# A change to a kernel

A Trainium2 kernel in raw Bass. Each change is traced through the code before it is run; then its result is given, and at the end why.

## The inputs

From the reference program:

~~~python
D_MODEL = 1024
BATCH = 1
SEQ = 256
DEPTH = 1
HG_HEADS = 4
HG_DK = 128
HG_DV = 128
HG_KEY_WIDTH = HG_HEADS * HG_DK
HG_WIDTH = HG_HEADS * HG_DV
HG_CHUNK = 64
MB_HEADS = 8
MB_DH = 64
MB_WIDTH = MB_HEADS * MB_DH
MB_BLOCK = 256
MB_TOPK = 3
MB_QCHUNK = 16
REL_BUCKETS = 32
REL_MAX_DIST = 128
N_GROUPS = 4
EXPERTS_PER_GROUP = 8
N_EXPERTS = N_GROUPS * EXPERTS_PER_GROUP
TOP_K = 2
EXPERT_HIDDEN = 512
MOE_BLOCK = 128
DN_ALPHA = (2.0 * DEPTH) ** 0.25
DN_BETA = (8.0 * DEPTH) ** -0.25
NORM_EPS = 1e-5
IN_SIZES = (HG_KEY_WIDTH, HG_KEY_WIDTH, HG_WIDTH, HG_WIDTH, MB_WIDTH, MB_WIDTH, MB_WIDTH, D_MODEL, D_MODEL)
IN_COLS = sum(IN_SIZES)
DEPTH_2 = 2
FOX_HEADS = 8
FOX_HEAD_DIM = 64
DIFF_HEADS = 4
DIFF_HEAD_DIM = 64
DIFF_V_DIM = 2 * DIFF_HEAD_DIM
FOX_WIDTH = FOX_HEADS * FOX_HEAD_DIM
DIFF_WIDTH = DIFF_HEADS * DIFF_V_DIM
MIX_WIDTH = FOX_WIDTH + DIFF_WIDTH
D_FF = 2816
Q_BLOCK = 128
ROPE_THETA = 10000.0
FFN_RES_WEIGHT = 0.5
IN_COLS_2 = int(sum(IN_SPLITS))
def setup_inputs(seed=0):
    out = dict(first_inputs(seed))
    for name, value in second_inputs(seed + 1).items():
        if name != "x":
            out[name + "_2"] = value
    return out
def setup_inputs(seed=0):
    import zlib
    import numpy as np
    out = dict(_drawn_inputs(seed))
    spreads = {}
    factors = {'lb_logits': 3.875,
     'hg_norm_g': 2.798,
     'rel_bias': 3.114,
     'b_group': 4.058,
     'b_expert': 4.35,
     'ffn1_norm_2': 4.287,
     'lambda_q1_2': 4.528,
     'diff_subln_2': 17.005,
     'ffn2_norm_2': 5.815,
     'final_norm_2': 7.493,
     'mix_norm_2': 2.973,
     'lambda_q2_2': 3.714,
     'lambda_k2_2': 3.305}
    for name, (base, spread) in spreads.items():
        noise = np.random.default_rng([zlib.crc32(name.encode()), seed]).standard_normal(out[name].shape)
        drawn = base * np.exp(spread * noise) if base else spread * noise
        out[name] = __import__('jax').numpy.asarray(drawn.astype(out[name].dtype))
    for name, factor in factors.items():
        out[name] = (out[name] * factor).astype(out[name].dtype)
    return out
~~~

## The kernel

This version passes the check below. Parts that the changes do not touch are left out, as marked.

~~~python
import math
from contextlib import ExitStack
import numpy as np
import concourse.bass as bass
from concourse import mybir
F32 = mybir.dt.float32
F32R = mybir.dt.float32r
I32 = mybir.dt.int32
ALU = mybir.AluOpType
ACT = mybir.ActivationFunctionType
AX = mybir.AxisListType
P = 128
T = 256
# ... lines 14 to 21 left out
BUCKETS = 32
# ... lines 23 to 30 left out
CHUNKS = D_FF // P
# ... lines 32 to 66 left out
CONSTS = {"ident": P, "ones": P, "tri": P, "tri_strict": P, "band": SUB * SUB,
# ... lines 68 to 121 left out
def program(nc, x_in, first_w, moe_w, layer_w, consts_in, late_in, iota_in, params_in, rows_in, b_v_in, out):
    ctx = ExitStack()
    with ctx:
# ... lines 125 to 145 left out
        consts = sb("consts", [P, c_n])
# ... lines 147 to 170 left out
        area, hi_front, _, lo_front, hi_back, lo_back, _, h_hi, h_lo, hid_hi, hid_lo = overlaid(
# ... lines 172 to 218 left out
        ps = [ctx.enter_context(nc.psum_tensor(f"bank{i}", [P, 512], F32)) for i in range(8)]
# ... lines 220 to 249 left out
        def const(name, parts=P):
            at, n = c_at[name]
            return consts[0:parts, at:at + n]
# ... lines 253 to 268 left out
        def lam_init(layer, i):
            at = c_at["lam_init"][0] + 2 * layer + i
            return consts[:, at:at + 1]
        def halves(bank):
            return ps[bank][:, :].rearrange("p (a t) -> p a t", a=2)
        MIXED_BANKS = (2, 3, 1, 0)
        GATE_BANKS = ((0, 1, 2, 3), MIXED_BANKS)
        PROJECT_BANKS = (0, 1, 6, 0, 1, 0, 1, 0, 1, 0, 1, 0)
# ... lines 277 to 313 left out
        ones, ident = const("ones"), const("ident")
# ... lines 315 to 318 left out
        def _(sp):
# ... lines 320 to 324 left out
            for n in range(FIRST_SLOTS):
                if n == 1:
# ... lines 327 to 329 left out
                    sp.dma_start(consts[:], consts_in).then_inc(S("tables_loaded"), 16)
# ... lines 331 to 374 left out
                sp.wait_ge(S("h_made"), 2 * p + 2)
                sp.dma_start(out[:, pair, :], h_t[:, pair, :]).then_inc(S("stored"), 16)
            sp.wait_ge(S("stored"), 16 * PAIRS)
        @block.gpsimd
        def _(pool):
            own = Chain(pool, S("pool_own"))
            pool.memset(h_t[:], 0.0).then_inc(S("band_p_zero"), 1)
            own(pool.memset(bias_row[:, T:2 * T], NEG))
            pool.wait_ge(S("bias_row_ready"), 1)
            pool.dma_start(scratch, bias_row).then_inc(S("bias_stored"), 16)
            pool.wait_ge(S("bias_stored"), 16)
            rows_of = MB_HEADS * 2 * T
            pool.dma_start(copies, bass.AP(tensor=scratch.tensor, offset=0, ap=[[0, P], [1, rows_of]]))\
                .then_inc(S("bias_copied"), 16)
            pool.wait_ge(S("bias_copied"), 16)
            src = bass.AP(tensor=copies.tensor, offset=P - 1, ap=[[rows_of - 1, P], [2 * T, MB_HEADS], [1, LOCAL]])
            pool.dma_start(bias, src).then_inc(S("bias_loaded"), 16)
            def attention():
                for n in range(MB_HEADS // 2):
                    pool.wait_ge(S("recip_ready"), n + 1)
                    for unit in range(2 * (n % 2), 2 * (n % 2) + 2):
                        for j in range(TT):
                            p = seen[:, unit, SEEN[j]]
                            m = pool.tensor_scalar(p, p, small[:, unit, 3, j:j + 1], None, ALU.mult)
                    m.then_inc(S("probs_ready"), 1)
            def normalised(layer, n):
                pool.wait_ge(S("pair_recip_ready"), 8 * layer + n + 1)
                first = 2 * (n % 2)
                for unit in (first, first + 1):
                    for j in range(TT):
                        p, r = seen[:, unit, SEEN[j]], small[:, unit, 3, j:j + 1]
                        m = pool.tensor_scalar(p, p, r, None, ALU.mult)
                    if n < 4 and unit == first:
                        own.mark(m)
                if n < 4:
                    own(m)
                    a, b = seen[:, first, :], seen[:, first + 1, :]
                    m = pool.tensor_tensor(b, b, a, ALU.add)
                m.then_inc(S("pair_probs_ready"), 1)
            def squares_folded(value):
                for i in range(2):
                    pool.wait_ge(S("sq_ready"), PAIRS * (1 + value) + 2 * i + 2)
                    a, b = sq[:, 4 * i:4 * i + 2, :], sq[:, 4 * i + 2:4 * i + 4, :]
                    pool.tensor_tensor(a, a, b, ALU.add).then_inc(S("sq_folded"), 1)
            def front_folded(n):
                pool.wait_ge(S("x_updates"), PAIRS * (n - 1) + 2)
                pool.tensor_tensor(h_t[:, 0:2, :], x_t[:, 0:2, :], x_t[:, 2:4, :], ALU.add)\
                    .then_inc(S("front_folded"), 1)
            def scaled(layer, f):
                for c in range(CHUNKS):
                    n = CHUNKS * (2 * layer + f) + c
                    pool.wait_ge(S("silu_done"), n + 1)
                    sg = gated[:, n % 2, :]
                    pool.tensor_tensor(sg, sg, stat[:, 3, :], ALU.mult).then_inc(S("silu_scaled"), 1)
            attention()
            front_folded(1)
            pool.wait_ge(S("wide_done"), PAIRS)
            pool.dma_start(iota, iota_in).then_inc(S("iota_loaded"), 16)
            pool.wait_ge(S("sum_ready"), 2)
            pool.memset(y, 0.0)
            pool.memset(share_t, 0.0).then_inc(S("combine_zero"), 1)
            front_folded(2)
            pool.wait_ge(S("x_updates"), 2 * PAIRS)
            pool.dma_start(three["late"], late_in).then_inc(S("late_loaded"), 16)
            for layer in range(LAYERS):
                squares_folded(3 * layer + 1)
                scaled(layer, 0)
                squares_folded(3 * layer + 2)
                for n in range(PAIRED):
                    normalised(layer, n)
                squares_folded(3 * layer + 3)
                scaled(layer, 1)
        @block.tensor
        def _(pe):
            def half(bank, i, parts=P):
                return ps[bank][0:parts, i * T:(i + 1) * T]
            def spread_factor(bank, n):
                pe.wait_ge(S("factor_ready"), n + 1)
                for j in range(TT):
                    m = pe.matmul(ps[bank][:, T + j * P:T + (j + 1) * P], r_tok[:, j:j + 1].to_broadcast([P, P]), ident,
# ... lines 455 to 464 stand in the diff
                        last = pe.matmul(ps[1][:, j:j + 1], sq[:, b, j * P:(j + 1) * P], ones[:, 0:1],
# ... lines 466 to 471 stand in the diff
                return pe.matmul(out_ap, a_lo, b_hi, start=False, stop=stop, **flags)
            def score(n):
                if n == 0:
                    pe.wait_ge(S("proj_read"), 8)
                else:
                    pe.wait_ge(S("score_read"), n)
                for j in range(TT):
                    for unit in range(2):
                        rows_of = slice(DH * unit, DH * (unit + 1))
                        last = pe.matmul(ps[2 + unit][:, SEEN[j]], mq[rows_of, n, j * P:(j + 1) * P],
                                         mk[rows_of, n, 0:(j + 1) * P], start=True, stop=True)
                last.then_inc(S("score_done"), 1)
            def turn(n):
                pe.wait_ge(S("probs_ready"), n + 1)
                if n:
                    pe.wait_ge(S("turned_copied"), n)
                for unit in range(2):
                    for i in range(3):
                        last = pe.transpose(ps[6 + unit][:, i * P:(i + 1) * P],
                                            seen[:, 2 * (n % 2) + unit, i * P:(i + 1) * P], ident)
                last.then_inc(S("turned"), 1)
            def values(n):
                pe.wait_ge(S("turned_copied"), n + 1)
                if n:
                    pe.wait_ge(S("o_copied"), n)
                else:
                    pe.wait_ge(S("bias_row_ready"), 1)
                    pe.wait_ge(S("proj_read"), 11)
                for i in range(TT):
                    for unit in range(2):
                        at = 512 + (2 * n + unit) * DH
                        last = pe.matmul(ps[5][DH * unit:DH * (unit + 1), i * P:T], vtok[:, i, at:at + DH],
                                         seen_t[:, unit, i * T:(i + 1) * T - i * P], start=i == 0, stop=i == TT - 1,
                                         skip_group_check=True)
                last.then_inc(S("o_ready"), 1)
            pe.wait_ge(S("x_loaded"), 16)
            def diagonal(d):
                pe.wait_ge(S("band_p_ready"), d + 1)
                for h in range(HG_HEADS):
                    last = pe.matmul(ps[4][WIN * h:WIN * (h + 1), 0:T], const("one_row")[:, WIN - 1 - d:2 * WIN - 1 - d],
                                     band_p[:, d % 2, h, :], start=d == 0, stop=d == SUB - 1)
                last.then_inc(S("band_done"), 1)
            def turn_band():
                pe.wait_ge(S("band_rows_ready"), 1)
                for j in range(TT):
                    last = pe.transpose(ps[4][:, j * P:(j + 1) * P], band_rows[:, j * P:(j + 1) * P], ident)
                last.then_inc(S("band_turned"), 1)
            def level(m):
                pe.wait_ge(S("level_ready"), m + 1)
                if m == 0:
                    pe.wait_ge(S("score_read"), PAIRS)
                elif m == 2:
                    pe.wait_ge(S("turned_copied"), PAIRS)
                n = SUB << m
                for h in range(HG_HEADS):
                    if m == 3:
                        last = pe.matmul(ps[7][:, h * P:(h + 1) * P], k_hg[:, h, 0:P], q_hg[:, h, P:T],
                                         start=True, stop=True)
                    for j in range(TT if m < 3 else 0):
                        late_t = q_hg[:, h, j * P:(j + 1) * P].rearrange("p (c two l) -> p c two l", two=2, l=n)[:, :, 1, :]
                        at = (2 * h + j) * (P // 2)
                        last = pe.matmul(ps[(2, 3, 6)[m]][:, at:at + P // 2].rearrange("p (c l) -> p c l", l=n),
                                         k_hg[:, h, j * P:(j + 1) * P], late_t, start=True, stop=True)
                last.then_inc(S("level_done"), 1)
            def hg_out():
                pe.wait_ge(S("hg_scores_ready"), 1)
                pe.wait_ge(S("proj_read"), 13)
                pe.wait_ge(S("o_copied"), PAIRS)
                for h in range(HG_HEADS):
                    bank = 4 + h // 2
                    pe.matmul(half(bank, h % 2), vtok[:, 0, h * P:(h + 1) * P], hg_scores[:, h, 0:2, :],
                              start=True, stop=False, skip_group_check=True)
                    last = pe.matmul(ps[bank][:, h % 2 * T + P:(h % 2 + 1) * T], vtok[:, 1, h * P:(h + 1) * P],
                                     hg_scores[:, h, 2, :], start=False, stop=True, skip_group_check=True)
                last.then_inc(S("hg_o_ready"), 1)
            def hg_sums():
                pe.wait_ge(S("hg_sq_ready"), 1)
                for n in range(HG_HEADS * TT):
                    last = pe.matmul(ps[3][:, n:n + 1], sq[:, n // 2, n % 2 * P:(n % 2 + 1) * P], ones[:, 0:1],
                                     start=True, stop=True)
                last.then_inc(S("hg_sum_ready"), 1)
            def hg_factors():
                pe.wait_ge(S("factor_ready"), 1)
                for n in range(HG_HEADS * TT):
                    last = pe.matmul(ps[6 + n // 4][:, n % 4 * P:(n % 4 + 1) * P],
                                     diff_stat[:, n:n + 1].to_broadcast([P, P]), ident, start=True, stop=True)
# ... lines 558 to 614 left out
                        m.then_inc(S("proj_done"), 1)
                    if k % 4 == 3:
                        quarter(u, 2 * side + k // 4)
            def value_block(u, i):
                n, v = V_FIRST + i, V_ORDER[i]
                pe.wait_ge(S("lo_a_ready"), n)
                for j in range(TT):
                    tokens = slice(j * P, (j + 1) * P)
                    pe.matmul(half(unit_bank(u), j), ones[0:1, :], b_v[:, v * VCOLS:(v + 1) * VCOLS],
                              start=True, stop=False)
                    for k in range(KB):
                        cols = slice(k * VCOLS, (k + 1) * VCOLS)
                        m = product(half(unit_bank(u), j), wide_hi(k)[:, tokens], wide_lo(k)[:, tokens],
                                    first_hi(n)[:, cols], first_lo(n)[:, cols], False, k == KB - 1)
                        if j == TT - 1 and k == KB - 1:
                            m.then_inc(S("slot_used"), 1)
                        if k % 4 == 3:
                            quarter(u, 2 * j + k // 4)
            units = projection_units()
            for u, (what, i) in enumerate(units):
                if u == 1:
                    pe.wait_ge(S("h_ready"), KB)
                if u == 2:
                    pe.wait_ge(S("params_loaded"), 16)
                    pe.wait_ge(S("tables_loaded"), 3 * 16)
                    pe.matmul(half(5, 0, 8), param("rel", 0, 8, BUCKETS), const("bucket", BUCKETS),
                              start=True, stop=True).then_inc(S("bias_row_done"), 1)
                earlier = [w for w in range(u) if unit_bank(w) == unit_bank(u)]
                if earlier:
                    pe.wait_ge(S("proj_read"), earlier[-1] + 1)
                if what == "v":
                    value_block(u, i)
                else:
                    for side in range(2):
                        column_block(u, side, i + side, half(unit_bank(u), side))
            def ab_side(j, side):
                n = AB_AT + j // 3
                for k in range(4):
                    at = (j % 3 * KB + side * 4 + k) * P
                    m = product(half(j % 4, side), first_hi(n)[:, at:at + P], first_lo(n)[:, at:at + P],
                                ab_hi(4 * side + k), ab_lo(4 * side + k), k == 0, k == 3)
                return m
            pe.wait_ge(S("proj_read"), FIRST_UNITS)
            pe.wait_ge(S("lo_a_ready"), AB_AT)
            pe.wait_ge(S("h_ready"), KB + PAIRS)
            for j in range(3):
                ab_side(j, 1)
            pe.wait_ge(S("h_ready"), KB + PAIRS + 2)
            for j in range(3):
                ab_side(j, 0).then_inc(S("ab_done"), 1)
            for j in range(3, KB):
                if j % 3 == 0:
                    pe.wait_ge(S("lo_a_ready"), AB_AT + j // 3)
                if j >= 4:
                    pe.wait_ge(S("mixed_ready"), j - 3)
                ab_side(j, 0)
                ab_side(j, 1).then_inc(S("ab_done"), 1)
            def out_block(j, k):
                i = OUT_AT + j * KB
                n, at = AB_AT + i // PER_SLOT, (i % PER_SLOT + k) * P
                return product(half(4 + j // 2, j % 2), first_hi(n)[:, at:at + P], first_lo(n)[:, at:at + P],
                               wide_hi(k), wide_lo(k), k == 0 and j % 2 == 0, k == KB - 1, skip_group_check=True)
            for k in range(KB - 1):
                pe.wait_ge(S("h_ready"), FIRST_H - KB + k + 1)
                out_block(0, k)
            pe.wait_ge(S("lo_a_ready"), AB_AT + 3)
            for k in range(KB - 1):
                out_block(1, k)
            pe.wait_ge(S("h_ready"), FIRST_H)
            out_block(0, KB - 1).then_inc(S("slot_used"), 1)
            out_block(1, KB - 1).then_inc(S("wide_done"), 1)
            for j in range(2, KB):
                if j == 4:
                    pe.wait_ge(S("lo_a_ready"), AB_AT + 4)
                elif j == 7:
                    pe.wait_ge(S("lo_a_ready"), AB_AT + 5)
                for k in range(KB):
                    last = out_block(j, k)
                if j % 2:
                    last.then_inc(S("wide_done"), 1)
# ... lines 695 to 700 stand in the diff
                    if j == 0 and k % 2 == 0:
                        pe.wait_ge(S("router_in"), k // 2 + 1)
                    at = ROUTER_AT + k * ROUTED
                    pe.matmul(out_ap, x_t[:, k, j * P:(j + 1) * P], first_raw(FIRST_SLOTS - 1)[:, at:at + ROUTED],
                              start=k == 0, stop=False)
                last = pe.matmul(out_ap, ones[0:1, :], row("b_router", 0, ROUTED), start=False, stop=True)
            last.then_inc(S("logits_done"), 1)
            for j in range(TT):
                for k in range(KB):
# ... lines 710 to 715 stand in the diff
            pe.matmul(ps[3][:, 0:EXPERTS], strict, assigned[:, 0, :], start=True, stop=True)
            pe.matmul(ps[3][:, EXPERTS:2 * EXPERTS], ones, assigned[:, 0, :], start=True, stop=False)
            pe.matmul(ps[3][:, EXPERTS:2 * EXPERTS], strict, assigned[:, 1, :], start=False, stop=True)
# ... lines 719 to 724 stand in the diff
                      start=True, stop=True)
            pe.matmul(ps[2][:, 192:192 + EXPERTS], counts_t[:, P:2 * P], few, start=True, stop=True)\
                .then_inc(S("starts_done"), 1)
            x_tok = vtok
            def combine(start, told=None):
                for side in range(2):
                    for g in range(GROUP):
                        rows_of = slice(WIN * g, WIN * (g + 1))
                        m = pe.matmul(half(4 + g, side), y[rows_of, side, :], share_t[rows_of, :],
                                      start=start and side == 0, stop=True, skip_group_check=True)
                        if told and side:
                            m.then_inc(S(told), 1)
            def expert_weights(n0, at, turn):
                m = n0 + at // SLOT
                if at % SLOT < D:
                    pe.wait_ge(moe_full[m], moe_fills(m) + 16 + 16 * turn)
                    settled(pe)
                return moe_slot(m)[:, at % SLOT:at % SLOT + D]
            pe.wait_ge(S("x_tok_ready"), 1)
            pe.wait_ge(S("combine_zero"), 1)
            combine(True)
            pe.wait_ge(S("meta_ready"), 1)
            def expert(turn, held):
                packed = pe.value_load(meta[0:1, bass.ds(EXPERT_SETS * turn + held, 1)], min_val=1,
                                       max_val=16 * (EXPERTS + ASSIGNED // WIN) + WINDOWS)
                before, passes = packed // 16, packed % 16
                n0 = EXPERT_SLOTS * held
                with pe.Fori(0, passes) as w:
                    pe.wait_ge(S("select_ready"), before + w + 1)
                    settled(pe)
                    for j in range(TT):
                        for g in range(GROUP):
                            m = pe.matmul(ps[2][WIN * g:WIN * (g + 1), 0:T], pick[:, j, :],
                                          x_tok[:, j, T * g:T * (g + 1)], start=j == 0, stop=j == TT - 1)
                    m.then_inc(S("picked_done"), 1)
                    pe.wait_ge(S("y_ready"), before + w + 1)
                    pe.wait_ge(S("share_t_ready"), before + w + 1)
                    settled(pe)
                    combine(False)
                    pe.wait_ge(S("picked_ready"), before + w + 1)
                    settled(pe)
                    for side in range(2):
                        m = pe.transpose(ps[1][:, P * (1 + side):P * (2 + side)], picked[:, side, :], ident)
                    m.then_inc(S("picked_turned"), 1)
                    for j in range(TT):
                        m = pe.transpose(ps[2][:, T + j * P:T + (j + 1) * P], share[:, j, :], ident)
                    m.then_inc(S("share_turned"), 1)
                    pe.wait_ge(S("picked_t_ready"), before + w + 1)
                    settled(pe)
                    for k in range(KB):
                        weights = expert_weights(n0, k * D, turn)
                        tokens = picked_t[:, k % 2, k // 2 * WIN:(k // 2 + 1) * WIN]
                        for g in range(GROUP):
                            m = pe.matmul(ps[0][WIN * g:WIN * (g + 1), 0:T], tokens, weights[:, T * g:T * (g + 1)],
                                          start=k == 0, stop=k == KB - 1)
                        if k == 2:
                            m.then_inc(S("expert_slot0_used"), 1)
                        elif k == 5:
                            m.then_inc(S("expert_slot1_used"), 1)
                    m.then_inc(S("up_done"), 1)
                    pe.wait_ge(S("hid_ready"), before + w + 1)
                    settled(pe)
                    pe.transpose(ps[1][:, 0:P], two["hid"], ident).then_inc(S("hid_turned"), 1)
                    pe.wait_ge(S("hid_t_ready"), before + w + 1)
                    settled(pe)
                    for k in range(4):
                        weights = expert_weights(n0, (KB + k) * D, turn)
                        tokens = two["hid_t"][:, k * WIN:(k + 1) * WIN]
                        for g in range(GROUP):
                            m = pe.matmul(ps[3][WIN * g:WIN * (g + 1), 0:T], tokens, weights[:, T * g:T * (g + 1)],
                                          start=k == 0, stop=k == 3)
                        if k == 0:
                            m.then_inc(S("expert_slot2_used"), 1)
                    m.then_inc(S("down_done"), 1)
            with pe.Fori(0, ROUNDS) as turn:
                for held in range(EXPERT_SETS):
                    expert(turn, held)
            for held in range(LAST_EXPERTS):
                expert(ROUNDS, held)
# ... lines 804 to 809 stand in the diff
            def weight_product(out_ap, q, at, b_hi, b_lo, start, stop, **flags):
                return product(out_ap, hi_of(q)[:, at:at + P], lo_of(q)[:, at:at + P], b_hi, b_lo,
                               start, stop, **flags)
            def block_ready(value, k):
                pe.wait_ge(S("h_ready"), FIRST_H + KB * (value - 1) + k + 1)
            def swiglu(layer, f):
                at = LAYER_SLOTS * layer + FFN2_AT * f
                first_chunk = CHUNKS * (2 * layer + f)
                value = 3 * layer + 1 + 2 * f
                def gate_up(c):
                    q, bank = at + c, GATE_BANKS[f][c % 4]
                    pe.wait_ge(S("lo_a_ready"), FIRST_SPLIT + q + 1)
                    if c >= 4:
                        pe.wait_ge(S("hid_made"), first_chunk + c - 3)
                    order = [(side, k) for side in range(2) for k in range(KB)]
                    for side, k in sorted(order, key=lambda n: n[1]) if c == 0 else order:
                        if c == 0 and side == 0:
                            block_ready(value, k)
                        if c == 1 and side == 1 and k == 0:
                            norm_sum(value)
                        m = weight_product(half(bank, side), q, (side * KB + k) * P, h_hi[:, k, :], h_lo[:, k, :],
                                           start=side == k == 0, stop=k == KB - 1, skip_group_check=True)
                    m.then_inc(S("a_used"), 1)
                def down(c):
                    q, n = at + c, first_chunk + c
                    pe.wait_ge(S("lo_b_ready"), ffn_slots(q))
                    pe.wait_ge(S("hid_made"), n + 1)
                    for j in range(KB):
                        m = weight_product(half(4 + j // 2, j % 2), q, (2 * KB + j) * P, hid_hi[:, n % 3, :],
                                           hid_lo[:, n % 3, :], start=c == 0 and j % 2 == 0, stop=c == CHUNKS - 1,
                                           skip_group_check=True)
                        if c == CHUNKS - 1 and j % 2:
                            m.then_inc(S("wide_done"), 1)
                    if c < CHUNKS - 1:
                        m.then_inc(S("b_used"), 1)
                gate_up(0)
                gate_up(1)
                for c in range(2, CHUNKS):
                    gate_up(c)
                    down(c - 2)
                down(CHUNKS - 2)
                down(CHUNKS - 1)
            def mixer(layer):
                at = LAYER_SLOTS * layer + MIX_AT
                value = 3 * layer + 2
                def evacuated(name):
                    if name[0] == "v":
                        pe.wait_ge(S("v_read"), V_SLOTS * layer + VALUES_AT.index(name) + 1)
                    else:
                        pe.wait_ge(S("qk_read"), PAIRED * layer + HEADS_AT.index(name) + 1)
                def project(u):
                    q, bank = at + u, PROJECT_BANKS[u]
                    pe.wait_ge(S("lo_a_ready"), FIRST_SPLIT + q + 1)
                    if bank in PROJECT_BANKS[:u]:
                        evacuated(MIX_ORDER[max(n for n in range(u) if PROJECT_BANKS[n] == bank)])
                    order = [(part, k) for part in range(2) for k in range(KB)]
                    for part, k in sorted(order, key=lambda n: n[1]) if u == 0 else order:
                        if u == 0 and part == 0:
                            block_ready(value, k)
                        if u == 1 and part == 1 and k == 0:
                            norm_sum(value)
                        first = part == k == 0 if u == 0 else k == 0
                        if MIX_ORDER[u][0] == "v":
                            tokens, cols = slice(part * P, (part + 1) * P), slice(k * VCOLS, (k + 1) * VCOLS)
                            m = product(half(bank, part), h_hi[:, k, tokens], h_lo[:, k, tokens],
                                        hi_of(q)[:, cols], lo_of(q)[:, cols], start=first, stop=k == KB - 1)
                        else:
                            m = weight_product(half(bank, part), q, (part * KB + k) * P, h_hi[:, k, :], h_lo[:, k, :],
                                               start=first, stop=k == KB - 1, skip_group_check=True)
                        if u == 1:
                            forget(part, k)
                    m.then_inc(S("a_used"), 1)
                def forget(j, k):
                    if j == k == 0:
                        pe.wait_ge(S("forget_w_ready"), layer + 1)
                    m = pe.matmul(ps[3][:, j * 8:j * 8 + 8], x_t[:, k, j * P:(j + 1) * P], forget_w[:, k, :],
                                  start=k == 0, stop=k == KB - 1)
                    if j == TT - 1 and k == KB - 1:
                        m.then_inc(S("forget_done"), 1)
                def factor_per_token():
# ... lines 890 to 909 left out
                def score(n):
# ... lines 911 to 920 left out
                    for j in range(TT):
# ... lines 922 to 925 left out
                        if n >= 4:
                            for unit in range(2):
                                few, h = slice(DH * unit, DH * unit + 8), 2 * (n - 4) + unit
                                m = pe.matmul(ps[2 + unit][:, SEEN[j]],
                                              ident[few, DH * unit + h:DH * unit + h + 1].to_broadcast([8, P]),
                                              ncum[few, 0:(j + 1) * P], start=False, stop=True)
                    m.then_inc(S("pair_scored"), 1)
                def turn(n):
# ... lines 934 to 938 left out
                    for unit in ((1,) if n < 4 else (0, 1)):
                        for i in range(3):
                            m = pe.transpose(ps[4 if n < 4 else 4 + unit][:, i * P:(i + 1) * P],
                                             seen[:, 2 * (n % 2) + unit, i * P:(i + 1) * P], ident)
# ... lines 943 to 967 left out
                def diff_factors(i):
# ... lines 969 to 972 left out
                    for n in range(4):
                        m = pe.matmul(ps[7][:, n * P:(n + 1) * P],
                                      diff_stat[:, 4 * i + n:4 * i + n + 1].to_broadcast([P, P]), ident,
                                      start=True, stop=True)
                    m.then_inc(S("od_factors"), 1)
                def out_part(k):
# ... lines 979 to 983 left out
                    for j in range(KB):
# ... lines 985 to 988 left out
                        m = weight_product(half(MIXED_BANKS[j // 2], j % 2), q, (side * KB + j) * P,
# ... lines 990 to 1054 left out
        def _(act):
# ... lines 1056 to 1122 left out
            def evacuate(u):
# ... lines 1124 to 1130 left out
                bank = unit_bank(u)
                if what == "v":
                    v = V_ORDER[i]
                    m = act.copy(vtok[:, :, v * VCOLS:(v + 1) * VCOLS], halves(bank))
                for side in range(2 if what == "t" else 0):
                    b = BLOCK_ORDER[i + side]
                    src, by = ps[bank][:, side * T:(side + 1) * T], param("b_in", b)
# ... lines 1138 to 1430 left out
        def _(dve):
# ... lines 1432 to 1512 left out
            def factor_of_tokens(bank, sums, n):
                dve.wait_ge(S("sum_ready"), sums)
                ts(r_tok[:], ps[bank][:, 0:TT], 1.0 / D, EPS, ALU.mult, ALU.add).then_inc(S("var_ready"), 1)
# ... lines 1516 to 1837 left out
            def swiglu(layer, f):
# ... lines 1839 to 1843 left out
                for c in range(CHUNKS):
                    n, bank = CHUNKS * (2 * layer + f) + c, GATE_BANKS[f][c % 4]
                    dve.wait_ge(S("a_used"), sum(i % LAYER_SLOTS != FFN2_AT - 1 for i in range(at + c + 1)))
                    sg, hid = gated[:, n % 2, :], hidden[:, n % 2, :]
                    tt(sg, ps[bank][:, 0:T], stat[:, 3, :], ALU.mult).then_inc(S("gate_scaled"), 1)
# ... lines 1849 to 1852 left out
                    own(tt(hid, sg, ps[bank][:, T:2 * T], ALU.mult))
# ... lines 1854 to 2017 left out
def constant_tables():
# ... lines 2019 to 2021 left out
    half = BUCKETS // 2
    d = np.maximum(bucket, 1).astype(np.float32)
    log_part = half + (np.log(d / np.float32(half)) / np.float32(math.log(MAX_DIST / half))
                       * np.float32(BUCKETS - half)).astype(np.int32)
    bucket = np.where(bucket < half, bucket, np.minimum(log_part, BUCKETS - 1))
# ... lines 2027 to 2030 left out
    tables = {
        "ident": np.eye(P), "ones": np.ones((P, P)), "tri": idx[:, None] <= idx[None, :],
# ... lines 2033 to 2069 left out
def layouts(i):
# ... lines 2071 to 2091 left out
    for n in range(LAYERS):
# ... lines 2093 to 2099 left out
        fq, fk, fv, _, dq, dk, dv = np.split(w2, np.cumsum([512, 512, 512, 8, 512, 512]), axis=1)
# ... lines 2101 to 2126 left out
    consts, late, iota = constant_tables()
# ... lines 2128 to 2130 left out
    return {"x": x, "first_w": first_w, "moe_w": moe_w, "layer_w": layer_w, "consts": consts, "late": late,
# ... lines 2132 to 2144 left out
~~~

## The check

Each version is built for the chip and then run in the instruction-level simulator with its race detector on. The run must end, and the outputs must be finite and agree with the reference within bounds. A version can fail by a data race, a semaphore race, a deadlock, NaN or inf, wrong values, a read of memory that it has not written, or a refusal by the build. The simulator fills memory that was never written with NaN and refuses most reads of bytes that still belong to an earlier tile. The race detector takes semaphore waits and drains, with what follows from them, as order. Queue order serves between TensorE's matmuls and transposes, except in the row-tile case below; on another engine it does not order a compute instruction's write after an earlier compute instruction's read, whatever the distance. It also counts as data races, when nothing orders them, two engines on one PSUM bank and 32-partition quadrant, reads included; two matmuls from different row tiles of one tiling mode into one bank and quadrant; and two Pool instructions in which different Q7 cores both read or both write the same 16 partitions, the cores being counted from each operand's start partition. A wait on an engine's compute instruction covers its earlier compute instructions. Most reads of SBUF or PSUM bytes last written under another tensor's name are refused, padding included.

## Change 1, to the kernel above

~~~diff
--- before.py
+++ after.py
@@ -455,10 +455,12 @@
                                   start=True, stop=True)
                 m.then_inc(S("factor_spread"), 1)
             def folded_sums(n):
+                keep_clock(5 if n == 1 else 7)
                 pe.wait_ge(S("folded"), 2 * n - 1)
                 for b in range(2):
                     last = pe.matmul(half(0, 0), ones, h_t[:, b, :], start=b == 0, stop=b == 1)
                 last.then_inc(S("sum_ready"), 1)
+                keep_clock(9 if n == 1 else 11)
                 pe.wait_ge(S("folded"), 2 * n)
                 for j in range(TT):
                     for b in range(2):
@@ -466,6 +468,9 @@
                                          start=b == 0, stop=b == 1)
                 last.then_inc(S("sum_ready"), 1)
                 spread_factor(1, n)
+            def keep_clock(n):
+                for _ in range(n):
+                    pe.matmul(half(3, 0), ident, consts[:, 0:T], start=True, stop=True)
             def product(out_ap, a_hi, a_lo, b_hi, b_lo, start, stop, **flags):
                 pe.matmul(out_ap, a_hi, b_hi, start=start, stop=False, **flags)
                 pe.matmul(out_ap, a_hi, b_lo, start=False, stop=False, **flags)
@@ -695,6 +700,7 @@
                 elif j == 6:
                     last.then_inc(S("slot_used"), 1)
             folded_sums(1)
+            keep_clock(2)
             for j in range(TT):
                 out_ap = ps[2][:, j * ROUTED:(j + 1) * ROUTED]
                 for k in range(KB):
@@ -710,6 +716,7 @@
                     last = pe.transpose(ps[4 + 2 * j + k // 4][:, k % 4 * P:(k % 4 + 1) * P],
                                         x_t[:, k, j * P:(j + 1) * P], ident)
             last.then_inc(S("x_tok_done"), 1)
+            keep_clock(6)
             pe.wait_ge(S("assigned_ready"), 1)
             assigned = routing[:, 0:TT * EXPERTS].rearrange("p (j e) -> p j e", j=TT)
             strict = const("tri_strict")
@@ -719,6 +726,7 @@
             pe.matmul(ps[3][0:EXPERTS, P:2 * P], assigned[:, 0, :], ones, start=True, stop=False)
             pe.matmul(ps[3][0:EXPERTS, P:2 * P], assigned[:, 1, :], ones, start=False, stop=True)\
                 .then_inc(S("counts_done"), 1)
+            keep_clock(1)
             pe.wait_ge(S("counts_ready"), 1)
             few = strict[0:EXPERTS, 0:EXPERTS]
             pe.matmul(ps[2][:, 160:160 + EXPERTS], counts_t[:, P:2 * P], ident[0:EXPERTS, 0:EXPERTS],
@@ -804,6 +812,7 @@
             pe.wait_ge(S("moe_done"), 1)
             combine(False, "wide_done")
             folded_sums(2)
+            keep_clock(4)
             def norm_sum(value):
                 pe.wait_ge(S("sq_summed"), value)
                 pe.matmul(half(4, 0), ones, sq[:, 0, :], start=True, stop=True).then_inc(S("sum_ready"), 1)
~~~

### Trace

1. The diff, hunk by hunk.
   - Hunk 1: `folded_sums` gains `keep_clock(5 or 7)` before the first `folded` wait and `keep_clock(9 or 11)` before the second.
   - Hunk 2: defines `keep_clock(n)`: n matmuls into `half(3, 0)` = `ps[3][0:128, 0:256]`, reading `ident` and `consts[:, 0:T]`. No semaphore is touched.
   - Hunk 3: 2 calls after `folded_sums(1)`, before the router matmuls on bank 2.
   - Hunk 4: 6 after `x_tok_done`, before the `assigned_ready` wait.
   - Hunk 5: 1 after `counts_done`, before the `counts_ready` wait.
   - Hunk 6: 4 after `folded_sums(2)`.

2. Operands. `half(bank, i, parts=P)` stands at the head of the tensor block, so the name resolves. Stationary `ident` is [128, 128] and moving `consts[:, 0:256]` is [128, 256], both F32 in SBUF. `c_n` covers at least `ident` (128) and `ones` (128), so columns 0:256 lie inside. The output is 256 fp32 = 1024 B, half of one 2 KiB bank. Are the constants loaded? The projection loop at u == 2 does `pe.wait_ge(S("tables_loaded"), 3 * 16)`, long before any call. Closed by that line.

3. Hunk 1, `folded_sums(1)`. The wide-product banks are `4 + j // 2`, that is 4 to 7. Bank 3 was last written by `ab_side(7, ...)`, since 7 % 4 = 3. In that loop the waits reach only `mixed_ready` 4 (j = 7, 7 - 3), which covers the reader of j = 3. Is the reader of j = 7 done? `pe.wait_ge(S("h_ready"), FIRST_H)` precedes the last `out_block(0, KB - 1)`, whose `wide_hi(7)` would be built from the mixed block 7. The lines that read that bank and raise `h_ready` are left out, so the link is probable but not shown. The sums themselves go to bank 0 and bank 1, and the spread goes to bank 1; `first_mm` on bank 3 clears only bank 3's bits.

4. Hunk 3. Between `folded_sums(1)` and the logits, bank 3 holds nothing that the printed lines read later; logits use bank 2 and x transposes use `4 + 2 * j + k // 4`, banks 4 to 7. No printed conflict.

5. Hunk 4. Six matmuls run into bank 3, then the wait for `assigned_ready`, then `pe.matmul(ps[3][:, 0:EXPERTS], strict, ..., start=True, ...)`. TensorE writes land in issue order per the Trainium skill's PSUM page, so these later matmuls overwrite the junk. Columns 32:64 begin with `start=True`, and so do 128:256 on partitions 0:32. Closed by those flags.

6. Hunk 5. Before it, bank 3 receives three results: columns 0:32 on 128 partitions, columns 32:64 on 128 partitions, and `ps[3][0:EXPERTS, P:2 * P]` on partitions 0:32, columns 128:256. The last of these carries `.then_inc(S("counts_done"), 1)`. The very next PE instruction is now a matmul into `ps[3][:, 0:256]` with `start=True`, which covers all three ranges.
   Does anything hold it back until the counts are read? The only following wait, `pe.wait_ge(S("counts_ready"), 1)`, comes after it. The matmul has no wait of its own.
   Who reads the counts? The next product uses `counts_t[:, P:2 * P]`, an operand in SBUF that must be filled from bank 3 before `counts_ready`. TensorE cannot read PSUM and neither can Pool or DMA, so the reader is VectorE or ScalarE. Its lines are left out, but it must start after `counts_done` and end before `counts_ready`.

7. Order of that read and the new write. The increment of `counts_done` belongs to the matmul before the new one, so it does not cover the new one. The reader is ordered after the counts product; the new matmul is ordered only after that same product on the PE queue. Neither waits on the other. They share bank 3, quadrant 0, and the same bytes in columns 128:256. The Trainium skill's PSUM page calls a TensorE write beside another engine's read of one bank and quadrant a collision.
   On values: the stored result would be `ident.T @ consts[:, 0:256]`, a copy of the constants, with column block 128:256 the second consts block in place of counts. Should the read come late, the counts read would be finite but wrong; the missing order exists on every schedule.

8. Hunk 6. `folded_sums(2)` follows `moe_done` and `combine`; bank 3's last PE use is the expert down product, whose reader leads to `y_ready`. The lines raising `moe_done` are left out. After the four matmuls, `gate_up(3)` with `GATE_BANKS[0]` = (0, 1, 2, 3) starts bank 3 at `start=side == k == 0`, which resets the bank. No fault shown.

9. Weighing. The operands build, no semaphore count changes, and no wait is added, so a deadlock or refusal has no source. The unguarded link in step 3 is only possible. Step 6's missing order is certain: the clock-keeping matmul after `counts_done` overwrites the bank while another engine reads the counts. The race detector should report this as a data race; wrong routing values would be the second consequence.

Verdict before the run: it fails with a data race (chance of passing: 3 in 100).

### Result

The version failed with a data race.

~~~text
PsumBankConflict: PSUM bank conflict (core 0): DVE READ(bank3) and the earlier PE WRITE(bank3) both use PSUM bank 3, partitions 0-31, and nothing orders them: the earlier instruction is PE instruction #1645 and engine DVE is only synchronized with PE instructions through #1644.
Prior Instruction I-2705 :  PE Matmult out=[dt.float32@bank3_set:[[512, 128], [1, 256]]] in=[dt.float32@consts_set:[[1142, 128], [1, 256]], dt.float32@consts_set:[[1142, 128], [1, 128]]] start_tensor_calc=True stop_tensor_calc=True tile_size=(128, 128) tile_position=(0, 0) 
Current Instruction I-14031 : DVE TensorCopy wait:S[counts_done]>=1 out=[dt.float32@probs_set+1024:[[2048, 32], [1, 128]]] in=[dt.float32@bank3_set+128:[[512, 32], [1, 128]]]  update:S[dve_own]++1
~~~

## Trying a fix

Steps 6 and 7 found it. PE #1645, [1, 256] at bank 3, is hunk 5's `keep_clock(1)`; DVE's TensorCopy of [1, 128] at `bank3_set+128`, 32 partitions, waits `counts_done` >= 1, which reaches only #1644. The filler needs a bank whose earlier uses are already ordered.

~~~diff
--- before.py
+++ after.py
@@ -727,6 +727,6 @@
             pe.matmul(ps[3][0:EXPERTS, P:2 * P], assigned[:, 1, :], ones, start=False, stop=True)\
                 .then_inc(S("counts_done"), 1)
-            keep_clock(1)
             pe.wait_ge(S("counts_ready"), 1)
+            pe.matmul(half(2, 1), ident, consts[:, 0:T], start=True, stop=True)
             few = strict[0:EXPERTS, 0:EXPERTS]
             pe.matmul(ps[2][:, 160:160 + EXPERTS], counts_t[:, P:2 * P], ident[0:EXPERTS, 0:EXPERTS],
~~~

The filler now stands after `counts_ready` and beside the starts products, which already wrote bank 2 there without a further wait, so earlier readers of that bank are ordered. It writes columns 256:512, clear of the starts at 160:224 and of the logits; the next products restart with `start=True`. Bank 3 keeps ranks and counts. No semaphore count changes. The remaining risk is a later filler in bank 3, in `folded_sums(2)` or after it, whose readers are left out. Chance of passing: 91 in 100.

The patched version passed the check.

The pass confirms the order: the matmul now stands behind `counts_ready`, in a half bank beside the products that follow. This cures the fault; the patched version was not run on a chip. It gives up the filler between `counts_done` and that wait. The forecast's "clear of the starts at 160:224 and of the logits" is partly a guess: the logits end at 2 * `ROUTED`, and the value of `ROUTED` is not printed. No run tested the other fillers, still in bank 3, one by one.

## Why change 1 failed

The check's rule decides the case: two engines on one PSUM bank and 32-partition quadrant need an order, reads included, and a semaphore increment on a compute instruction covers that instruction and its engine's earlier compute instructions, not a later one. Before the change, `pe.wait_ge(S("counts_ready"), 1)` came directly after the counts product and held every later PE write back. A run on a chip could go wrong too: by the Trainium skill's PSUM page, such an overlap raises `PSUM_COLLISION` and the read mostly gets wrong data.

The trace in hindsight. The trace's forecast was right. Steps 6 and 7 decided it. The message adds that the reader is VectorE, where the trace could name only VectorE or ScalarE.

Step 5's "Closed by those flags" holds for what it asks, the PE values; flags do not order a reader on another engine, and the six writes' safety against earlier bank-3 readers rests on left-out lines. Step 1 is wrong in "2 calls": the diff adds one call there, `keep_clock(2)`, which issues two matmuls, and the counts given for hunks 4 to 6 are likewise matmuls of one call each. Steps 3 and 8 rested on left-out lines: the reader of `ab_side(7, ...)` and the lines raising `moe_done`. Step 8 is also wrong that bank 3's last PE use before hunk 6 is the expert down product: the 7 and 11 filler matmuls that hunk 1 puts into `folded_sums(2)` come between, and no step followed them to bank 3's earlier readers. The patched version still writes bank 3 in `folded_sums`, `keep_clock(2)`, `keep_clock(6)` and `keep_clock(4)`, and it passed the check with them.

To carry over. When filler matmuls go after a product whose completion another engine waits on, check that they do not share a bank and quadrant with that engine's coming reads or writes, unless a wait puts the fillers after those accesses or those accesses after the fillers: an increment on the earlier product does not cover a later write.
